# A change to a kernel

A Trainium2 kernel in Tile. Each change is traced through the code before it is run; then its result is given, and at the end why.

## The inputs

From the reference program:

~~~python
D_MODEL = 1024
BATCH = 1
SEQ = 256
DEPTH = 2
CHUNK = 64
QBLOCK = 128
MIX_WIDTH = D_MODEL
HEAD_DIM = 64
CONV_WIDTH = MIX_WIDTH // 4
CONV_K = 3
ATT_WIDTH = (MIX_WIDTH - CONV_WIDTH) // 2
DSA_HEADS = ATT_WIDTH // HEAD_DIM
CHK_HEADS = ATT_WIDTH // HEAD_DIM
ROPE_DIM = HEAD_DIM // 4
ROPE_THETA = 500000.0
IDX_HEADS = 8
IDX_DIM = 32
IDX_ROPE_DIM = IDX_DIM // 4
TOPK_MAX = 256
BAND_CHUNKS = 8
REL_CLIP = 128
REL_SIZE = (CHUNK - 1) + REL_CLIP + 1
MEM_LEN = 256
MEM_HEADS = 4
MEM_HEAD_DIM = D_MODEL // MEM_HEADS
D_FF = 4 * D_MODEL
LN_EPS = 1e-5
ALPHA = (2.0 * DEPTH) ** 0.25
BETA = (8.0 * DEPTH) ** -0.25
IN_SIZES = (CONV_WIDTH, CONV_WIDTH, CONV_WIDTH,
            DSA_HEADS * HEAD_DIM, HEAD_DIM, HEAD_DIM,
            IDX_HEADS * IDX_DIM, IDX_DIM, IDX_HEADS,
            CHK_HEADS * HEAD_DIM, CHK_HEADS * HEAD_DIM, CHK_HEADS * HEAD_DIM)
IN_WIDTH = sum(IN_SIZES)
DEPTH_2 = 4
N_MIXERS = 3
PLE_DIM = 256
EPS = 1e-6
N_NORMS = 5
RET_HEADS = 4
def setup_inputs(seed=0):
    out = dict(first_inputs(seed))
    for name, value in second_inputs(seed + 1).items():
        if name != "x":
            out[name + "_2"] = value
    return out
def setup_inputs(seed=0):
    import zlib
    import numpy as np
    out = dict(_drawn_inputs(seed))
    spreads = {}
    factors = {'gm_ln_b_2': 8.0}
    for name, (base, spread) in spreads.items():
        noise = np.random.default_rng([zlib.crc32(name.encode()), seed]).standard_normal(out[name].shape)
        drawn = base * np.exp(spread * noise) if base else spread * noise
        out[name] = __import__('jax').numpy.asarray(drawn.astype(out[name].dtype))
    for name, factor in factors.items():
        out[name] = (out[name] * factor).astype(out[name].dtype)
    return out
~~~

## The kernel

This version passes the check below. Parts that the changes do not touch are left out, as marked.

~~~python
import math
from contextlib import ExitStack
import concourse.bass as bass
import concourse.tile as tile
from concourse import mybir
from concourse._compat import with_exitstack
F32 = mybir.dt.float32
F32R = mybir.dt.float32r
I32 = mybir.dt.int32
AF = mybir.ActivationFunctionType
ALU = mybir.AluOpType
AX = mybir.AxisListType
P = 128
D = 1024
ALPHA = 4.0 ** 0.25
IALPHA = 1.0 / ALPHA
LN_EPS = 1e-5
EPS = 1e-6
NEG = -1e30
LAG = 2
STEPS = 1
LAGS = {"A": 1, "B": 1, "cq": 1, "ck": 1, "cv": 1, "F": 1, "H": 1, "mo": 4, "ff1": 4, "ff2": 3,
        "rq": 4, "rk": 4, "rv": 1, "rg": 1, "dq": 1, "dk": 1, "dv": 1, "gv": 3, "gu": 1,
        "fg": 5, "fu": 5, "fo": 4, "pg": 5}
SPLIT_AHEAD = 1
LOAD_AHEAD = 6
WBUFS = 14
DEFER = (1, 1, 1, 1, 1, 1, 1, 1)
MKV = {(0, 0): "M", (0, 1): "M", (0, 2): "M", (0, 3): (0, 0), (1, 0): (0, 2), (1, 1): "M", (1, 2): "M", (1, 3): (1, 0)}
PU = "tr"
RBUFS = 5
BANKS = {"pj": ("pj", 2), "tr": ("tr", 2), "acc": ("pa{t}", 2), "at": ("pa{t}", 2)}
EB = ("E", 2)
ETB = ("ET", 2)
XBUFS = 4
BACK, CUT = 1, 3
HI_ENG = "s"
LO_ENG = "v"
CB_W = 2 * 2 * 128 + 4 + 4 + 4 * 128
# ... lines 40 to 47 left out
):
    nc = tc.nc
    V, S, G, T = nc.vector, nc.scalar, nc.gpsimd, nc.tensor
    const = ctx.enter_context(tc.tile_pool(name="const", bufs=1))
    wr = ctx.enter_context(tc.tile_pool(name="wr", bufs=RBUFS))
    wp = ctx.enter_context(tc.tile_pool(name="wp", bufs=WBUFS))
    sb = ctx.enter_context(tc.tile_pool(name="sb", bufs=1))
    sm = ctx.enter_context(tc.tile_pool(name="sm", bufs=2))
    ps = ctx.enter_context(tc.tile_pool(name="ps", bufs=2, space=bass.MemoryType.PSUM))
    dr = ctx.enter_context(tc.tile_pool(name="dr", bufs=XBUFS, space=bass.MemoryType.DRAM))
    tiles = {}
    shared = {}
    def order_of(n):
        seq = [("in", 0)]
        for j in range(1, n):
            seq.append(("in", j))
            if j < n - 2:
                seq.append(("out", j - 1))
        return seq + [("out", j) for j in range(max(n - 3, 0), n)]
    plan = []
    def colblock(key, mat, c0, n, gain=None):
        v = mat.rearrange("(k p) n -> p k n", p=P)
        for i in range(4):
            plan.append((key + (i,), "w", [P, 2, n], v[:, 2 * i:2 * i + 2, c0:c0 + n],
                         gain and (gain[0], gain[1], 2 * i)))
    def rowblock(key, mat, kts):
        v = mat.rearrange("(k p) n -> p k n", p=P)
        for i, k in enumerate(kts):
            plan.append((key + (i,), "w", [P, 1, D], v[:, k:k + 1, :], None))
    def aux(key, tag, shape, src):
        plan.append((key, tag, shape, src, None))
    def bcast_row(ap2d):
        n = ap2d.shape[-1]
        return ap2d.broadcast(0, P) if hasattr(ap2d, "broadcast") else ap2d.partition_broadcast(P)
    def memory_blocks(l, pos):
        return [j for j in range(4) if MKV[l, j] == pos]
    def fill(l, which):
        for m in range(2):
            for j in memory_blocks(m, (l, which)):
                colblock(("mkv", m, j), w_mkv[m], 512 * j, 512)
    MIXG = [("A", 1152, 424), ("B", 768, 384), ("cq", 1576, 384), ("ck", 1960, 384),
            ("cv", 2344, 384), ("F", 0, 512), ("H", 512, 256)]
    MIXK = [0, 1, 5, 6, 7, 2, 3, 4]
# ... lines 91 to 119 left out
    FG = [(512 * j, min(512, 2816 - 512 * j)) for j in range(6)]
    for i in range(4):
        if i % 3 == 0:
# ... lines 123 to 127 left out
            for what, h in order_of(4):
                if what == "in":
                    colblock(("rv", i, h), ret_in[r], 2048 + 512 * h, 512, (i, 0))
                    colblock(("rg", i, h), ret_in[r], 4096 + 512 * h, 512, (i, 0))
                else:
# ... lines 133 to 172 left out
    BUFS = {"big8": 2, "grow": 1, "kv": 4}
    def load(limit):
        while state["load"] < len(plan) and wnum[plan[state["load"]][0]] <= limit:
# ... lines 176 to 178 left out
            if tag == "w":
                t_ = wr.tile([P, 1024], F32, tag="wraw", name=nm)
# ... lines 181 to 183 left out
            else:
                t_ = sb.tile(shape, F32, tag=tag, name=nm, bufs=BUFS[tag])
                nc.sync.dma_start(t_, src)
                tiles[key] = t_
    def split(limit):
        while state["split"] < len(weights) and state["split"] <= limit:
# ... lines 190 to 197 left out
            for i in range(2):
                h_ = wp.tile([P, 512], F32R, tag="wh", name="wh")[:, :step]
                l_ = wp.tile([P, 512], F32R, tag="wl", name="wl")[:, :step]
                r_ = raw[:, i * step:(i + 1) * step]
                tiles[key].append((h_, l_))
                if gain:
                    gc = ngc[:, gain[0], gain[1], gain[2] + i:gain[2] + i + 1]
                    if he == "s":
                        S.activation(h_, r_, AF.Copy, scale=gc)
                    else:
                        V.tensor_scalar(out=h_, in0=r_, scalar1=gc, scalar2=None, op0=ALU.mult)
                    V.scalar_tensor_tensor(out=l_, in0=r_, scalar=gc, in1=h_.bitcast(F32), op0=ALU.mult,
                                           op1=ALU.subtract)
                else:
                    copy(he, h_, r_)
                    (V if le == "v" else G).tensor_tensor(out=l_, in0=r_, in1=h_.bitcast(F32), op=ALU.subtract)
    def load_rows(src, t, tag):
        r = []
        for h in range(2):
            a = sb.tile([P, 512], F32, tag=f"{tag}{t}", name="row", bufs=2)
            nc.sync.dma_start(a, src[t * P:(t + 1) * P, 512 * h:512 * h + 512])
            r.append(a)
        return r
    tab = const.tile([P, P + 8], F32, name="tab")
# ... lines 222 to 227 left out
    pos_i = const.tile([P, 2], I32, name="pos_i")
    nc.sync.dma_start(pos_i, positions.rearrange("o (t p) -> p (o t)", p=P))
    lnc = const.tile([P, 2, 3, 2, 8], F32, name="lnc")
    ngc = const.tile([P, 4, 3, 8], F32, name="ngc")
    gbs = const.tile([P, 8], F32, name="gbs")
    cwc = const.tile([P, 2, 2, 3], F32, name="cwc")
    def load_columns():
        nc.sync.dma_start(lnc, ln_cols)
        with nc.allow_non_contiguous_dma(reason="a few words a partition"):
            for l in range(2):
                for c in range(2):
                    nc.sync.dma_start(cwc[:, l, c, :], conv_w[l, :, c * P:(c + 1) * P].rearrange("j p -> p j"))
        nc.sync.dma_start(ngc, ng_cols)
        nc.sync.dma_start(gbs, gm_bs)
    identr = const.tile([P, P], F32R, name="identr")
    V.tensor_copy(identr, ident)
    mhalf = const.tile([P, 1], F32, name="mhalf")
    G.memset(mhalf, -0.5)
    def bank(kind, t, shape, nm):
        tag, n = BANKS[kind]
        return ps.tile(shape, F32, tag=tag.format(t=t), name=nm, bufs=n)
    def transpose4(t, srcs, nm, kind="tr"):
        p = bank(kind, t, [P, 4, P], nm)
        for i, s in enumerate(srcs):
            T.transpose(p[:, i, :], s, ident)
        return p
    def copy(eng, o, i):
        if eng == "s":
            S.copy(o, i)
        else:
            V.tensor_copy(o, i)
    def rsqrt(dst, var_eps):
        G.tensor_tensor(out=dst, in0=var_eps, in1=mhalf, op=ALU.pow)
    def small(shape, nm):
        return sm.tile(shape, F32, tag=nm, name=nm,
                       bufs=1 if nm[:-1] in ("rope", "bn", "gst", "dex") else 2)
    class Parts:
        def __init__(self):
            self.banks = []
        def hi(self, k):
            return self.banks[k // 4][0][:, k % 4, :]
        def lo(self, k):
            return self.banks[k // 4][1][:, k % 4, :]
    def newbank(t):
        return tuple(sb.tile([P, 4, P], F32R, tag=f"h{t}", name=f"part{t}", bufs=8) for _ in range(2))
    def cut(bank, sl, src, scale=1.0, rows=slice(0, P), hi_eng="s"):
        hi, lo = bank[0][rows, sl, :], bank[1][rows, sl, :]
        if scale == 1.0:
            copy(hi_eng, hi, src)
            V.tensor_tensor(out=lo, in0=src, in1=hi.bitcast(F32), op=ALU.subtract)
        else:
            S.activation(hi, src, AF.Copy, scale=scale)
            V.scalar_tensor_tensor(out=lo, in0=src, scalar=scale, in1=hi.bitcast(F32), op0=ALU.mult,
                                   op1=ALU.subtract)
    def mm3(outs, xh, xl, ws, start, stop):
        n = len(outs)
        for a, b, s0, s1 in ((xh, 0, start, False), (xh, 1, False, False), (xl, 0, False, stop)):
            for i in range(n):
                T.matmul(outs[i], a, ws[i][b], start=s0, stop=s1)
# ... lines 287 to 289 left out
    def flush(t):
        while later[t]:
            later[t].pop(0)()
        for d in due[t]:
            d[0] -= 1
        while due[t] and due[t][0][0] <= 0:
            due[t].pop(0)[1]()
        for _ in range(STEPS):
            if behind[t] and next(behind[t][0], True):
                behind[t].pop(0)
    def drain(t):
        while behind[t]:
            if next(behind[t][0], True):
                behind[t].pop(0)
    def defer(t, on, fn):
        if on:
            later[t].append(fn)
        else:
            fn()
    def trip(t, src, nkk):
        w = 32 * nkk
        xt = sb.tile([P, 512], F32, tag=ETB[0].format(t=t), name="xt", bufs=ETB[1])[:, :4 * w]
        V.transpose(xt.rearrange("p (q k a) -> p q k a", q=4, a=32), src.rearrange("p (k q a) -> p q k a", q=4, a=32))
        d_ = dr.tile([4, 32, 4, P], F32, tag=f"xd{t}", name="xd")
        dv = d_.rearrange("q a i e -> (q a i e)")[0:P * 4 * w].rearrange("(q a i e) -> q a i e", q=4, a=32, i=4)
        for i in range(4):
            nc.sync.dma_start(dv[:, :, i, :].rearrange("q a e -> a q e"),
                              xt[32 * i:32 * i + 32, :].rearrange("a (q e) -> a q e", q=4))
        return dv.rearrange("q a i e -> (q a) (i e)")
    def put_off(t, n, f):
        due[t].append([n, f])
        due[t].sort(key=lambda d: d[0])
    def turn_to(t, src, nkk, dst):
        back = trip(t, src, nkk)
        if len(dst.shape) == 3:
            put_off(t, BACK, lambda: nc.sync.dma_start(src, back))
            put_off(t, CUT, lambda: S.copy(dst.rearrange("p k (i b) -> p k i b", b=32),
                                           src.rearrange("p (i k b) -> p k i b", i=4, b=32)))
        else:
            put_off(t, BACK, lambda: nc.sync.dma_start(dst.rearrange("p i k b -> p (i k b)"), back))
    def turn_by_dma(t, src, nkk, parts, j, square=None, at=CUT):
# ... lines 331 to 333 left out
        def fin():
            bank = parts.banks[j] = newbank(t)
            zv = z.rearrange("p (i k b) -> p k i b", i=4, k=nkk)
            hi, lo = (x[:, 0:nkk, :].rearrange("p k (i b) -> p k i b", i=4) for x in bank)
            if square:
                f = sb.tile([P, 4, P], F32, tag=f"tq{t}", name="ffT", bufs=2)
                S.activation(f[:, 0:nkk, :].rearrange("p k (i b) -> p k i b", i=4), zv, AF.Square, scale=square)
                cut(bank, slice(0, nkk), f[:, 0:nkk, :])
            else:
                S.copy(hi, zv)
                V.tensor_tensor(out=lo, in0=zv, in1=hi.bitcast(F32), op=ALU.subtract)
        put_off(t, at, fin)
    def proj(t, xT, key, n, kind="pj"):
        p = bank(kind, t, [P, 512], "pj")
        for i in range(4):
            w = yield key + (i,)
            for kk in range(2):
                k = 2 * i + kk
                mm3([p[:, :n]], xT.hi(k), xT.lo(k), [w[kk]], k == 0, k == 7)
            flush(t)
        return p
    def newacc(t):
        return [bank("acc", t, [P, 512], f"acc{h}") for h in range(2)]
    def outproj(t, acc, key, nk, xT, k0, first, last, res=None):
        for i in range(nk):
# ... lines 359 to 361 left out
            if last and i == nk - 1:
                for h in range(2):
                    mm3(acc[h:h + 1], xT.hi(k), xT.lo(k), ws[h:h + 1], first and i == 0, True)
            else:
                mm3(acc, xT.hi(k), xT.lo(k), ws, first and i == 0, False)
            if res is not None and i == 0:
                for kk in range(8):
# ... lines 369 to 372 left out
    PI = math.pi
    TWO_PI = 2 * PI
# ... lines 375 to 380 left out
    MAGIC = 1.5 * 2.0 ** 23
    c16 = const.tile([P, 2, 16], F32, name="c16")
    s16 = const.tile([P, 2, 16], F32, name="s16")
    c8 = const.tile([P, 2, 8], F32, name="c8")
    s8 = const.tile([P, 2, 8], F32, name="s8")
    def rotary_tables():
        posf = const.tile([P, 2], F32, name="posf")
        V.tensor_copy(posf, pos_i)
        tmp = sb.tile([P, 4, 2, 8], F32, tag=EB[0].format(t=0), name="angles", bufs=EB[1])
        ang, kq, khi, angc = (tmp[:, i] for i in range(4))
        for t in range(2):
            V.tensor_scalar(out=ang[:, t, :], in0=freq, scalar1=posf[:, t:t + 1], scalar2=None, op0=ALU.mult)
        def rnd(dst, src, scale):
            V.tensor_scalar(out=dst, in0=src, scalar1=scale, scalar2=MAGIC, op0=ALU.mult, op1=ALU.add)
            V.tensor_scalar(out=dst, in0=dst, scalar1=-MAGIC, scalar2=None, op0=ALU.add)
        def flat(a):
            return a.rearrange("p t f -> p (t f)")
        def madd(dst, a, c, b):
            V.scalar_tensor_tensor(out=flat(dst), in0=flat(a), scalar=c, in1=flat(b), op0=ALU.mult, op1=ALU.add)
        rnd(kq, ang, 1.0 / TWO_PI)
        rnd(khi, kq, 2.0 ** -12)
        V.tensor_scalar(out=khi, in0=khi, scalar1=2.0 ** 12, scalar2=None, op0=ALU.mult)
        V.tensor_tensor(out=kq, in0=kq, in1=khi, op=ALU.subtract)
        for pc in pieces:
            madd(ang, khi, -pc, ang)
# ... lines 406 to 409 left out
        V.tensor_scalar(out=angc, in0=ang, scalar1=PI / 2, scalar2=None, op0=ALU.add)
        V.tensor_scalar(out=kq, in0=angc, scalar1=PI, scalar2=-TWO_PI, op0=ALU.is_gt, op1=ALU.mult)
        V.tensor_tensor(out=angc, in0=angc, in1=kq, op=ALU.add)
        LIM = 3.1415925
# ... lines 414 to 418 left out
        V.tensor_scalar(out=s16[:, :, 0:8], in0=s16[:, :, 8:16], scalar1=-1.0, scalar2=None, op0=ALU.mult)
# ... lines 420 to 422 left out
    def rope(v, nh, half, c, s, t):
        a = small([P, 9, 16], "ropea")[:, :nh, :2 * half]
        b = small([P, 9, 16], "ropeb")[:, :nh, :2 * half]
        cbx = c[:, t:t + 1, :].to_broadcast([P, nh, 2 * half])
        V.tensor_tensor(out=a, in0=v[:, :, 0:2 * half], in1=cbx, op=ALU.mult)
        V.tensor_tensor(out=b[:, :, 0:half], in0=v[:, :, half:2 * half],
                        in1=s[:, t:t + 1, 0:half].to_broadcast([P, nh, half]), op=ALU.mult)
        V.tensor_tensor(out=b[:, :, half:], in0=v[:, :, 0:half],
                        in1=s[:, t:t + 1, half:].to_broadcast([P, nh, half]), op=ALU.mult)
        V.tensor_tensor(out=v[:, :, 0:2 * half], in0=a, in1=b, op=ALU.add)
    def softmax_bank(t, src, nh, nkt, sums=None, maxs=None, normalise=True, e=None):
        nm_ = maxs if maxs is not None else small([P, 4], f"nmx{t}")[:, :nh]
        V.tensor_reduce(out=nm_, in_=src, axis=AX.X, op=ALU.max, negate=True)
        su = sums if sums is not None else small([P, 4], f"sume{t}")[:, :nh]
        if e is None:
            e = sb.tile([P, 512], F32, tag=EB[0].format(t=t), name="E", bufs=EB[1])
# ... lines 439 to 449 left out
    def turn_bank(t, e, nh):
        pt = transpose4(t, [e[:, i * P:(i + 1) * P] for i in range(4)], "ptp", "at")
        et = sb.tile([P, 4, P], F32, tag=ETB[0].format(t=t), name="ET", bufs=ETB[1])
        return pt, et, et.rearrange("p (h k) q -> p h k q", h=nh)
    def transposed(t, rows, hi_eng="s"):
        xT = Parts()
        for b in range(2):
            p = transpose4(t, [rows[b][:, i * P:(i + 1) * P] for i in range(4)], "xTp")
            xT.banks.append(newbank(t))
            cut(xT.banks[b], slice(0, 4), p, hi_eng=hi_eng)
        return xT
    def layer_norm(t, l, which, acc, last):
# ... lines 462 to 465 left out
        V.bn_aggr(out=mv, in_=st_)
        ve = small([P, 1], f"ve{t}")
        V.tensor_scalar(out=ve, in0=mv[:, 1:2], scalar1=LN_EPS / ALPHA ** 2, scalar2=None, op0=ALU.add)
        rs = small([P, 1], f"rs{t}")
        rsqrt(rs, ve)
        if last:
            h_ = sb.tile([P, D], F32, tag=f"x{t}", name=f"x{t}")
            gb = tiles[("lnGB",)]
            for h in range(2):
                sl = slice(512 * h, 512 * h + 512)
                V.tensor_scalar(out=h_[:, sl], in0=acc[h], scalar1=mv[:, 0:1], scalar2=rs[:, 0:1],
                                op0=ALU.subtract, op1=ALU.mult)
                V.tensor_tensor(out=h_[:, sl], in0=h_[:, sl], in1=gb[:, 0, sl], op=ALU.mult)
                V.tensor_tensor(out=h_[:, sl], in0=h_[:, sl], in1=gb[:, 1, sl], op=ALU.add)
            return h_
        nm = small([P, 1], f"nm{t}")
        V.scalar_tensor_tensor(out=nm, in0=mv[:, 0:1], scalar=-1.0, in1=rs, op0=ALU.mult, op1=ALU.mult)
        xT = Parts()
        for h in range(2):
            z = sb.tile([P, 512], F32, tag=f"rA{t}", name="z", bufs=2)
            xf = sb.tile([P, 4, P], F32, tag=f"rB{t}", name="xf", bufs=2)
            p = bank("tr", t, [P, 4, P], "xTp")
            xT.banks.append(newbank(t))
            for c in range(2):
                sl = slice(256 * c, 256 * c + 256)
                if c:
                    S.activation(z[:, sl], acc[h][:, sl], AF.Identity, bias=nm[:, 0:1], scale=rs[:, 0:1])
                else:
                    V.tensor_scalar(out=z[:, sl], in0=acc[h][:, sl], scalar1=mv[:, 0:1], scalar2=rs[:, 0:1],
                                    op0=ALU.subtract, op1=ALU.mult)
                for i in (2 * c, 2 * c + 1):
                    k = 4 * h + i
# ... lines 498 to 502 left out
    def rms_scale(t, srcs, nm):
        ms = small([P, 2], f"ms{t}")
        for b in range(2):
            jk = sb.tile([P, 512], F32, tag=f"rA{t}", name="junk", bufs=2)
            S.activation(jk, srcs[b], AF.Square, scale=1.0 / 32.0, accum_out=ms[:, b:b + 1])
        me = small([P, 1], f"me{t}")
        V.scalar_tensor_tensor(out=me, in0=ms[:, 0:1], scalar=EPS, in1=ms[:, 1:2], op0=ALU.add, op1=ALU.add)
        rs = small([P, 1], f"{nm}{t}")
        rsqrt(rs, me)
        return rs
    def prenorm(t, h):
        hT = transposed(t, [h[:, 0:512], h[:, 512:1024]])
        rs = rms_scale(t, [h[:, 0:512], h[:, 512:1024]], "rsp")
        return hT, rs
    def postnorm(t, acc, h, i, which):
        gr = tiles[("ng", i, which)]
        zs = []
        rs = rms_scale(t, acc, "rsq")
        for b in range(2):
            z = sb.tile([P, 512], F32, tag=f"rB{t}", name="z", bufs=2)
            V.tensor_tensor(out=z, in0=acc[b], in1=gr[:, 512 * b:512 * b + 512], op=ALU.mult)
            zs.append(z)
        for b in range(2):
            sl = slice(512 * b, 512 * b + 512)
            V.scalar_tensor_tensor(out=h[:, sl], in0=zs[b], scalar=rs[:, 0:1], in1=h[:, sl],
                                   op0=ALU.mult, op1=ALU.add)
    def get2(key, shape, tag, bufs=1):
        if key not in shared:
            shared[key] = sb.tile(shape, F32, tag=tag, name="_".join(str(s) for s in key), bufs=bufs)
        return shared[key]
    memLo = sb.tile([P, 2, 8, P], F32R, tag="big8", name="memLo", bufs=2)
    memT = {}
    def memory_rows(t):
        rows = tiles[("memr", t)]
        m_ = Parts()
        mh = sb.tile([P, 8, P], F32R, tag=f"x{t}", name=f"memHi{t}")
        for b in range(2):
            p = transpose4(t, [rows[:, (4 * b + i) * P:(4 * b + i + 1) * P] for i in range(4)], "mTp")
            m_.banks.append((mh[:, 4 * b:4 * b + 4, :], memLo[:, t, 4 * b:4 * b + 4, :]))
            cut(m_.banks[b], slice(0, 4), p)
        memT[t] = m_
    def mixer(t, l, xT):
# ... lines 545 to 551 left out
        DQ = sb.tile([P, 512], F32, tag=f"rA{t}", name="DQ", bufs=2)
        I = sb.tile([P, 296], F32, tag=f"U{t}", name="I", bufs=3)
        S.copy(I, pA[:, 128:424])
        V.tensor_copy(DQ[:, 384:448], pA[:, 0:64])
        dv = get2(("dv", l, t), [P, 64], f"dv{t}")
        V.tensor_copy(dv, pA[:, 64:128])
        rope(I[:, 0:288].rearrange("p (h d) -> p h d", d=32), 9, 4, c8, s8, t)
        iws = small([P, 8], f"iws{t}")
        V.tensor_scalar(out=iws, in0=I[:, 288:296], scalar1=8.0 ** -0.5, scalar2=None, op0=ALU.mult)
        ik4 = sb.tile([P, 4, 32], F32, tag=f"rB{t}", name="ik4", bufs=2)
        V.tensor_copy(ik4, I[:, 256:288].rearrange("p (o d) -> p o d", o=1).to_broadcast([P, 4, 32]))
        p = transpose4(t, [I[:, 0:128], I[:, 128:256], ik4.rearrange("p a d -> p (a d)")], "iqp")
        iqT = sb.tile([P, 2, P], F32, tag=f"tq{t}", name="iqT", bufs=2)
        S.copy(iqT, p[:, 0:2, :])
        ikT = get2(("ikT", l), [P, 256], "ikT")
        S.copy(ikT[:, own], p[:, 2, :])
        pB = yield from proj(t, xT, ("B", l), 384)
        S.copy(DQ[:, 0:384], pB[:, 0:384])
        rope(DQ[:, 0:448].rearrange("p (h d) -> p h d", d=64), 7, 8, c16, s16, t)
        V.tensor_copy(DQ[:, 448:512], DQ[:, 384:448])
        p = transpose4(t, [DQ[:, i * P:(i + 1) * P] for i in range(4)], "dqp")
        dqT = sb.tile([P, 3, P], F32, tag=f"tq{t}", name="dqT", bufs=2)
        S.copy(dqT, p[:, 0:3, :])
        dkT = get2(("dkT", l), [P, 256], "dkT")
        S.copy(dkT[:, own], p[:, 3, :])
        score = sb.tile([P, 256], F32, tag=f"sc{t}", name="score")[:, :nk]
        for b0 in (0, 2):
# ... lines 579 to 583 left out
            for b in range(2):
                rv = sb.tile([P, 2, nk], F32, tag=EB[0].format(t=t), name="rl", bufs=EB[1])
                S.activation(rv, ips[b], AF.Relu)
                for i in range(2):
                    h = b0 + b + 4 * i
                    if h == 0:
                        V.tensor_scalar(out=score, in0=rv[:, i, :], scalar1=iws[:, 0:1], scalar2=None, op0=ALU.mult)
                    else:
                        V.scalar_tensor_tensor(out=score, in0=rv[:, i, :], scalar=iws[:, h:h + 1], in1=score,
                                               op0=ALU.mult, op1=ALU.add)
        G.memset(score[0:64, nk - 64:nk], -3e38)
# ... lines 595 to 598 left out
        V.tensor_scalar(out=score, in0=score, scalar1=-3.4e38, scalar2=NEG, op0=ALU.is_gt, op1=ALU.mult)
        def six_heads(qT, kT_of, vs, bias_of, place):
            for pair in ([[0, 2, 4], [1, 3, 5]],) if t == 0 else ([[0, 2], [1, 3]], [[4], [5]]):
# ... lines 602 to 609 left out
                for b, hs in enumerate(pair):
                    ss = sb.tile([P, 512], F32, tag=EB[0].format(t=t), name="ss", bufs=EB[1])
# ... lines 612 to 628 left out
                for b in range(2):
                    pt = transpose4(t, [es[b][:, i * P:(i + 1) * P] for i in range(n * nkt)], "ptp", "at")
                    et = sb.tile([P, 4, P], F32, tag=ETB[0].format(t=t), name="ET", bufs=ETB[1])
                    copy("s" if b else "v", et[:, :n * nkt, :], pt[:, :n * nkt, :])
                    turned.append((pt, et))
                yield
# ... lines 635 to 637 left out
                    for i, h in enumerate(hs):
                        for kt in range(nkt):
                            T.matmul(pt[r:r + 64, i, :], vs(kt, h), et[:, i * nkt + kt, :],
                                     start=(kt == 0), stop=(kt == nkt - 1))
                    i = 0
                    while i < n:
                        bk, c = place(hs[i] // 2)
                        m = 1
                        while i + m < n and place(hs[i + m] // 2) == (bk, c + m):
                            m += 1
                        cut(yT.banks[bk], slice(c, c + m), pt[r:r + 64, i:i + m, :], IALPHA, rows=slice(r, r + 64))
                        i += m
                yield
        pq = yield from proj(t, xT, ("cq", l), 384)
        cq = sb.tile([P, 512], F32, tag=f"rB{t}", name="cq", bufs=2)
        S.copy(cq[:, :384], pq[:, :384])
        cqT = sb.tile([P, 3, P], F32, tag=f"tq{t}", name="cqT", bufs=2)
        def turn(src, dst, nm):
            p = transpose4(t, [src[:, i * P:(i + 1) * P] for i in range(3)], nm)
            S.copy(dst, p[:, 0:3, :])
        defer(t, DEFER[6], lambda: turn(cq, cqT, "cqp"))
        if l == 0:
            defer(t, DEFER[6], lambda: memory_rows(t))
        pk = yield from proj(t, xT, ("ck", l), 384)
        ck = sb.tile([P, 512], F32, tag=f"rB{t}", name="ck", bufs=2)
        S.copy(ck[:, :384], pk[:, :384])
        ckT = get2(("ckT", l), [P, 3, 256], "kv", 4)
        defer(t, DEFER[6], lambda: turn(ck, ckT[:, :, own], "ckp"))
        behind[t].append(six_heads(dqT, lambda h, r: dkT[r:r + 64, :nk], lambda kt, h: shared[("dv", l, kt)],
                                   lambda hs: score.rearrange("p (o k) -> p o k", o=1).to_broadcast([P, len(hs), nk]),
                                   lambda j: divmod(5 + j, 4)))
        pv = yield from proj(t, xT, ("cv", l), 384)
        cv = get2(("cv", l, t), [P, 384], f"U{t}", 3)
        S.copy(cv, pv[:, :384])
        BT = tiles[("BT", l)]
        pF = yield from proj(t, xT, ("F", l), 512)
        cf = sb.tile([P, 512], F32, tag=f"rB{t}", name="cf", bufs=2)
        S.copy(cf, pF)
        behind[t].append(six_heads(cqT, lambda h, r: ckT[r:r + 64, h // 2, :nk],
                  lambda kt, h: shared[("cv", l, kt)][:, 64 * h:64 * h + 64],
                  lambda hs: BT[:, hs[0]:hs[-1] + 1:2, 256 - nk:256], lambda j: divmod(2 + j, 4)))
        pH = yield from proj(t, xT, ("H", l), 256)
        V.tensor_tensor(out=cf[:, 256:512], in0=cf[:, 256:512], in1=pH[:, 0:256], op=ALU.mult)
        cu = get2(("cu", l), [P, 772], "grow", 1)
        ut = cu[:, 0:516].rearrange("p (c n) -> p c n", c=2)
        gt = cu[:, 516:772].rearrange("p (c n) -> p c n", c=2)
        o = P * t
        def turn_conv():
            p = transpose4(t, [cf[:, i * P:(i + 1) * P] for i in range(4)], "ycp")
            if t == 0:
                G.memset(ut[:, :, 0:2], 0.0)
            S.copy(ut[:, :, o + 2:o + P + 2], p[:, 2:4, :])
            S.copy(gt, p[:, 0:2, :])
        def taps():
            y = cf[:, 0:256].rearrange("p (c n) -> p c n", c=2)
            for c in range(2):
                V.tensor_scalar(out=y[:, c, :], in0=ut[:, c, o:o + P], scalar1=cwc[:, l, c, 0:1], scalar2=None, op0=ALU.mult)
                for j in (1, 2):
                    V.scalar_tensor_tensor(out=y[:, c, :], in0=ut[:, c, o + j:o + P + j], scalar=cwc[:, l, c, j:j + 1],
                                           in1=y[:, c, :], op0=ALU.mult, op1=ALU.add)
            V.tensor_tensor(out=y, in0=y, in1=gt, op=ALU.mult)
            cut(yT.banks[0], slice(0, 2), y, IALPHA)
        due[t].append([1, turn_conv])
        due[t].append([2, taps])
        due[t].sort(key=lambda d: d[0])
        mems = memory_blocks(l, "M")
        for j in mems[:1]:
            yield from memory_block(t, l, j)
        for j in mems[1:]:
            yield from memory_block(t, l, j)
        drain(t)
        acc = newacc(t)
        yield from outproj(t, acc, ("mix", l), 8, yT, 0, True, True, xT)
        return acc
    def memory_block(t, l, j):
        own = slice(t * P, (t + 1) * P)
        p = yield from proj(t, memT[t], ("mkv", l, j), 512)
        if j < 2:
            r_ = sb.tile([P, 512], F32, tag=f"rB{t}", name="mk", bufs=2)
            S.copy(r_, p)
            kT = get2(("mkT", l, j), [P, 8, 4, 32], "kv", 4)
            turn_to(t, r_, 4, kT[:, 4 * t:4 * t + 4])
        else:
            vv = get2(("mv", l, t), [P, D], "kv", 4)
            S.copy(vv[:, 512 * (j - 2):512 * (j - 1)], p)
    def fillers(t, l, which):
        for m in range(2):
            for j in memory_blocks(m, (l, which)):
                yield from memory_block(t, m, j)
    def cross(t, l, xT):
        qT = []
        oT = Parts()
        for j in range(2):
            p = yield from proj(t, xT, ("mq", l, j), 512)
            q = sb.tile([P, 512], F32, tag=f"rA{t}", name="mqr", bufs=2)
            if j:
                V.tensor_scalar(out=q, in0=p, scalar1=0.0625, scalar2=None, op0=ALU.mult)
            else:
                S.mul(q, p, 0.0625)
            pt = transpose4(t, [q[:, i * P:(i + 1) * P] for i in range(4)], "mqp")
            qT.append(sb.tile([P, 4, P], F32, tag=f"tq{t}", name="mqT", bufs=2))
            copy("s" if j else "v", qT[j], pt)
        for b in range(2):
            kT = shared[("mkT", l, b)]
            sp = bank("at", t, [P, 2, 256], "msp")
            for i in range(2):
                for c in range(2):
                    T.matmul(sp[:, i, :].rearrange("p (i b) -> p i b", b=32), qT[b][:, 2 * i + c, :], kT[:, :, 2 * i + c, :],
                             start=(c == 0), stop=(c == 1))
            pt, et, ev = turn_bank(t, softmax_bank(t, sp, 2, 2), 2)
            copy("v", et, pt)
            o = pt
            for i in range(2):
                for c in range(2):
                    c0 = 512 * b + 256 * i + 128 * c
                    for kt in range(2):
                        T.matmul(o[:, 2 * i + c, :], shared[("mv", l, kt)][:, c0:c0 + P], ev[:, i, kt, :],
                                 start=(kt == 0), stop=(kt == 1))
            oT.banks.append(newbank(t))
            cut(oT.banks[b], slice(0, 4), o, IALPHA)
        acc = newacc(t)
        yield from outproj(t, acc, ("mo", l), 8, oT, 0, True, True, xT)
        return acc
    def mlp(t, l, xT):
        acc = newacc(t)
        fT = Parts()
        for what, j in order_of(8):
            if what == "in":
                p = yield from proj(t, xT, ("ff1", l, j), 512)
                r_ = sb.tile([P, 512], F32, tag=f"rA{t}", name="ffr", bufs=2)
                V.tensor_scalar(out=r_, in0=p, scalar1=0.0, scalar2=None, op0=ALU.max)
                fT.banks.append(None)
                turn_by_dma(t, r_, 4, fT, j, IALPHA ** 0.5)
            else:
                yield from outproj(t, acc, ("ff2", l, j), 4, fT, 4 * j, j == 0, j == 7, xT if j == 0 else None)
        return acc
    def scaled(t, rs, c, nm):
        r = small([P, 1], f"{nm}{t}")
        V.tensor_scalar(out=r, in0=rs, scalar1=c, scalar2=None, op0=ALU.mult)
        return r
    def retention(t, i, hT, rs):
        own = slice(t * P, (t + 1) * P)
        nt = t + 1
        rc_sb = tiles[("cb", i)]
        rcos = rc_sb[:, 0:256].rearrange("p (t f) -> p t f", t=2)
        rsin = rc_sb[:, 256:512].rearrange("p (t f) -> p t f", t=2)
        qdec = rc_sb[:, 512:516]
        kdec = rc_sb[:, 516:520]
        rmask = rc_sb[:, 520:1032].rearrange("p (h n) -> p h n", h=4)
        sq = small([P, 4], f"sq{t}")
        V.tensor_scalar(out=sq, in0=qdec, scalar1=rs[:, 0:1], scalar2=None, op0=ALU.mult)
        sk = scaled(t, rs, 1.0 / 16.0, "sk")
        hr = scaled(t, rs, 0.5, "hr")
        cbx = rcos[:, t:t + 1, :].to_broadcast([P, 4, P])
        sbx = rsin[:, t:t + 1, :].to_broadcast([P, 4, P])
        qT = [sb.tile([P, 4, 4, 32], F32, tag=f"tq{t}", name="rqT", bufs=2) for _ in range(2)]
        for nm in ("rq", "rk"):
            for j in range(2):
                p = yield from proj(t, hT, (nm, i, j), 512)
                xs = sb.tile([P, 4, P], F32, tag=f"rA{t}", name="rxs", bufs=2)
                xf = xs.rearrange("p a f -> p (a f)")
                if nm == "rq":
                    for k in range(2):
                        S.activation(xf[:, 256 * k:256 * k + 256], p[:, 256 * k:256 * k + 256], AF.Copy,
                                     scale=sq[:, 2 * j + k:2 * j + k + 1])
                else:
                    S.activation(xf, p, AF.Copy, scale=sk[:, 0:1])
                b = sb.tile([P, 4, P], F32, tag=f"rB{t}", name="rb", bufs=2)
                V.tensor_tensor(out=b, in0=xs, in1=sbx, op=ALU.mult)
                V.tensor_tensor(out=xs, in0=xs, in1=cbx, op=ALU.mult)
                xv = xs.rearrange("p (h c) f -> p h c f", c=2)
                bv = b.rearrange("p (h c) f -> p h c f", c=2)
                V.tensor_tensor(out=xv[:, :, 0, :], in0=xv[:, :, 0, :], in1=bv[:, :, 1, :], op=ALU.subtract)
                V.tensor_tensor(out=xv[:, :, 1, :], in0=xv[:, :, 1, :], in1=bv[:, :, 0, :], op=ALU.add)
                turn_to(t, xf, 4, qT[j] if nm == "rq" else get2(("rkT", i, j), [P, 2, 4, P], "kv", 4)[:, t])
        acc = newacc(t)
        oT = Parts()
        for what, h in order_of(4):
            if what == "in":
                p = yield from proj(t, hT, ("rv", i, h), 512)
                vv = get2(("rv", i, h, t), [P, 512], f"U{t}", 3)
                S.activation(vv, p, AF.Copy, scale=rs[:, 0:1])
                kT = shared[("rkT", i, h // 2)]
                sp = bank("tr", t, [P, 2, P], "rsp")
                for c in range(nt):
                    kt = t - c
                    for d in range(2):
                        f = 2 * (h % 2) + d
                        T.matmul(sp[:, c, :].rearrange("p (i b) -> p i b", b=32), kT[:, kt, f, :],
                                 qT[h // 2][:, :, f, :], start=(d == 0), stop=(d == 1))
                sm_ = sb.tile([P, 2, P], F32, tag=f"sc{t}", name="rsm")
                V.tensor_tensor(out=sm_[:, 0, :], in0=sp[:, 0, :], in1=rmask[:, h, :], op=ALU.mult)
                if t:
                    V.tensor_scalar(out=sm_[:, 1, :], in0=sp[:, 1, :], scalar1=kdec[:, h:h + 1], scalar2=None,
                                    op0=ALU.mult)
                pg = yield from proj(t, hT, ("rg", i, h), 512)
                th = sb.tile([P, 512], F32, tag=f"rA{t}", name="rth", bufs=2)
                S.activation(th, pg, AF.Tanh, scale=hr[:, 0:1])
                V.scalar_tensor_tensor(out=th, in0=th, scalar=1.0, in1=pg, op0=ALU.add, op1=ALU.mult)
                y = bank("tr", t, [P, 512], "ry")
                for c in range(nt):
                    T.matmul(y, sm_[:, c, :], shared[("rv", i, h, t - c)], start=(c == 0), stop=(c == nt - 1))
                o = sb.tile([P, 512], F32, tag=f"rB{t}", name="ro", bufs=2)
                ms = small([P, 1], f"rms{t}")
                S.activation(o, y, AF.Square, scale=1.0 / math.sqrt(512.0), accum_out=ms)
                V.tensor_scalar(out=ms, in0=ms, scalar1=EPS, scalar2=None, op0=ALU.add)
                rr = small([P, 1], f"rrr{t}")
                rsqrt(rr, ms)
                V.tensor_tensor(out=rr, in0=rr, in1=hr, op=ALU.mult)
                V.scalar_tensor_tensor(out=o, in0=y, scalar=rr[:, 0:1], in1=th, op0=ALU.mult, op1=ALU.mult)
                oT.banks.append(None)
                turn_by_dma(t, o, 4, oT, h)
            else:
                yield from outproj(t, acc, ("ro", i, h), 4, oT, 4 * h, h == 0, h == 3)
        return acc
    def dilated(t, hT, rs):
        own = slice(t * P, (t + 1) * P)
        nkt = t + 1
        nk = P * nkt
        hpb = 4 // nkt
        sq = scaled(t, rs, 0.125, "sk")
        oT = Parts()
        def attend(BT, qT, kT, vv, us, mx, sm_):
            firsts = [0, 1] if t == 0 else [0, 1, 4, 5]
            for b0 in range(0, len(firsts), 2):
                sps = [bank("at", t, [P, 512], "dsp").rearrange("p (h k) -> p h k", h=hpb) for _ in range(2)]
                for i in range(hpb):
                    for b in range(2):
                        h = firsts[b0 + b] + 2 * i
                        r = 64 * (h % 2)
                        T.matmul(sps[b][:, i, :].rearrange("p (i b) -> p i b", b=32), qT[r:r + 64, h // 2, :],
                                 kT[r:r + 64, 0:4 * nkt, h // 2, :], start=True, stop=True)
                sls = [slice(h0, h0 + 2 * hpb - 1, 2) for h0 in firsts[b0:b0 + 2]]
                es = []
                for b in range(2):
                    ss = sb.tile([P, 512], F32, tag=EB[0].format(t=t), name="ss", bufs=EB[1])
                    ssv = ss.rearrange("p (h k) -> p h k", h=hpb)
                    V.tensor_tensor(out=ssv, in0=sps[b], in1=BT[:, sls[b], 256 - nk:256], op=ALU.add)
                    es.append(softmax_bank(t, ssv, hpb, nkt, sums=sm_[:, sls[b]], maxs=mx[:, sls[b]],
                                           normalise=False, e=ss))
                yield
                turned = []
                for b in range(2):
                    turned.append(turn_bank(t, es[b], hpb))
                    copy("s" if b else "v", turned[b][1], turned[b][0])
                yield
                for b, (pt, et, ev) in enumerate(turned):
                    for i in range(hpb):
                        h = firsts[b0 + b] + 2 * i
                        for kt in range(nkt):
                            T.matmul(pt[:, i, 0:64], ev[:, i, kt, :], vv[:, kt, 64 * h:64 * h + 64],
                                     start=(kt == 0), stop=(kt == nkt - 1))
                    copy("v" if b else "s", us[:, sls[b], :], pt[:, 0:hpb, 0:64])
                yield
        def join(hf, U, mall, sall):
            mn = small([P, 8], f"dmn{t}")
            V.tensor_tensor(out=mn, in0=mall[:, 0, :], in1=mall[:, 1, :], op=ALU.min)
            V.tensor_tensor(out=mn, in0=mn, in1=mall[:, 2, :], op=ALU.min)
            V.tensor_tensor(out=mall, in0=mn.rearrange("p (o h) -> p o h", o=1).to_broadcast([P, 3, 8]),
                            in1=mall, op=ALU.subtract)
            eall = small([P, 3, 8], f"dex{t}")
            S.activation(eall, mall, AF.Exp)
            V.tensor_tensor(out=sall, in0=sall, in1=eall, op=ALU.mult)
            den = small([P, 8], f"dden{t}")
            V.tensor_tensor(out=den, in0=sall[:, 0, :], in1=sall[:, 1, :], op=ALU.add)
            V.tensor_tensor(out=den, in0=den, in1=sall[:, 2, :], op=ALU.add)
            V.reciprocal(den, den)
            V.tensor_tensor(out=eall, in0=eall, in1=den.rearrange("p (o h) -> p o h", o=1).to_broadcast([P, 3, 8]),
                            op=ALU.mult)
            for g in range(3):
                V.tensor_tensor(out=U[g], in0=U[g],
                                in1=eall[:, g, :].rearrange("p (h o) -> p h o", o=1).to_broadcast([P, 8, 64]),
                                op=ALU.mult)
                if g:
                    V.tensor_tensor(out=U[0], in0=U[0], in1=U[g], op=ALU.add)
            uf = U[0].rearrange("p h d -> p (h d)")
            yield
            pt = transpose4(t, [uf[:, k * P:(k + 1) * P] for k in range(4)], "dop")
            oT.banks.append(newbank(t))
            cut(oT.banks[hf], slice(0, 4), pt)
        for hf in range(2):
            U = []
            mall = small([P, 3, 8], f"dmx{t}")
            sall = small([P, 3, 8], f"dsm{t}")
            for g in range(3):
                p = yield from proj(t, hT, ("dq", hf, g), 512)
                r_ = sb.tile([P, 512], F32, tag=f"rA{t}", name="dqr", bufs=2)
                S.activation(r_, p, AF.Copy, scale=sq[:, 0:1])
                qT = sb.tile([P, 4, P], F32, tag=f"tq{t}", name="ddqT", bufs=2)
                turn_to(t, r_, 4, qT)
                p = yield from proj(t, hT, ("dk", hf, g), 512)
                r_ = sb.tile([P, 512], F32, tag=f"rB{t}", name="dkr", bufs=2)
                S.activation(r_, p, AF.Copy, scale=rs[:, 0:1])
                kT = get2(("ddkT", hf, g), [P, 8, 4, 32], "kv", 4)
                turn_to(t, r_, 4, kT[:, 4 * t:4 * t + 4])
                p = yield from proj(t, hT, ("dv", hf, g), 512)
                vv = get2(("ddv", hf, g), [P, 2, 512], "kv", 4)
                S.activation(vv[:, t, :], p, AF.Copy, scale=rs[:, 0:1])
                us = sb.tile([P, 8, 64], F32, tag=f"U{t}", name="dUs", bufs=3)
                U.append(us)
                behind[t].append(attend(tiles[("db", hf, g)], qT, kT, vv, us, mall[:, g, :], sall[:, g, :]))
            behind[t].append(join(hf, U, mall, sall))
        drain(t)
        acc = newacc(t)
        for hf in range(2):
            yield from outproj(t, acc, ("do", hf), 4, oT, 4 * hf, hf == 0, hf == 1)
        return acc
    def gmlp(t, hT, rs):
        if t == 0:
            ws = tiles[("gws",)]
            G.affine_select(out=ws, in_=ws, pattern=[[0, 8], [-1, P]], compare_op=ALU.is_ge, fill=0.0, base=0,
                            channel_multiplier=1)
            wsT = sb.tile([P, 8, P], F32, tag="kv", name="wsT", bufs=4)
            for b in range(2):
                pt = transpose4(t, [ws[:, 4 * b + k, :] for k in range(4)], "wsp")
                V.tensor_copy(wsT[:, 4 * b:4 * b + 4, :], pt)
            shared["wsT"] = wsT
        wsT = shared["wsT"]
        st_ = small([P, 4, 6], f"gst{t}")
        vs = []
        for j in range(4):
            p = yield from proj(t, hT, ("gv", j), 512)
            tag, nb = (f"U{t}", 3) if j < 3 else (EB[0].format(t=t), EB[1])
            v = sb.tile([P, 512], F32, tag=tag, name="gvr", bufs=nb)
            S.activation(v, p, AF.Gelu, scale=rs[:, 0:1])
            V.bn_stats(out=st_[:, j, :], in_=v)
            vs.append(v)
        mv = small([P, 2], f"mv{t}")
        V.bn_aggr(out=mv, in_=st_)
        ve = small([P, 1], f"ve{t}")
        V.tensor_scalar(out=ve, in0=mv[:, 1:2], scalar1=EPS, scalar2=None, op0=ALU.add)
        r2 = small([P, 1], f"rs{t}")
        rsqrt(r2, ve)
        gg, gb = tiles[("gmg",)], tiles[("gmb",)]
        for j in range(4):
            sl = slice(512 * j, 512 * j + 512)
            V.tensor_scalar(out=vs[j], in0=vs[j], scalar1=mv[:, 0:1], scalar2=r2[:, 0:1],
                            op0=ALU.subtract, op1=ALU.mult)
            V.tensor_tensor(out=vs[j], in0=vs[j], in1=gg[:, sl], op=ALU.mult)
            (V if j == 0 else G).tensor_tensor(out=vs[j], in0=vs[j], in1=gb[:, sl], op=ALU.add)
        acc = newacc(t)
        oT = Parts()
        for what, j in order_of(4):
            if what == "in":
                p = yield from proj(t, hT, ("gu", j), 512)
                u = sb.tile([P, 512], F32, tag=f"rA{t}", name="gur", bufs=2)
                S.activation(u, p, AF.Gelu, scale=rs[:, 0:1])
                sp = bank("tr", t, [P, 2, 256], "gsp")
                o = sb.tile([P, 512], F32, tag=f"rB{t}", name="gor", bufs=2)
                for k in range(2):
                    g = 2 * j + k
                    T.matmul(sp[:, k, :], wsT[:, g, :], vs[j][:, 256 * k:256 * k + 256], start=True, stop=True)
                for k in range(2):
                    g = 2 * j + k
                    V.scalar_tensor_tensor(out=o[:, 256 * k:256 * k + 256], in0=sp[:, k, :], scalar=gbs[:, g:g + 1],
                                           in1=u[:, 256 * k:256 * k + 256], op0=ALU.add, op1=ALU.mult)
                oT.banks.append(None)
                turn_by_dma(t, o, 4, oT, j)
            else:
                yield from outproj(t, acc, ("go", j), 4, oT, 4 * j, j == 0, j == 3)
        return acc
    def swiglu(t, i, hT, rs):
        hr = scaled(t, rs, 0.5, "hr")
        sc = small([P, 1], f"fsc{t}")
        V.tensor_tensor(out=sc, in0=rs, in1=hr, op=ALU.mult)
        acc = newacc(t)
        fT = Parts()
        pT = shared[("pT", i, t)] = Parts()
        pT.banks.append(None)
        for what, j in order_of(6):
            if (what, j) == ("in", 3):
                pr = sb.tile([P, 256], F32, tag=f"sc{t}", name="pr")
                nc.sync.dma_start(pr, p2[i, t * P:(t + 1) * P, :])
            if (what, j) == ("in", 4):
                turn_by_dma(t, pr, 2, pT, 0, at=18)
            if what == "in":
                n = FG[j][1]
                nkk = n // P
                pg = yield from proj(t, hT, ("fg", i, j), n)
                th = sb.tile([P, 512], F32, tag=f"rA{t}", name="fth", bufs=2)[:, :n]
                S.activation(th, pg[:, :n], AF.Tanh, scale=hr[:, 0:1])
                V.scalar_tensor_tensor(out=th, in0=th, scalar=1.0, in1=pg[:, :n], op0=ALU.add, op1=ALU.mult)
                pu = yield from proj(t, hT, ("fu", i, j), n, PU)
                f = sb.tile([P, 512], F32, tag=f"rB{t}", name="ffu", bufs=2)[:, :n]
# ... lines 1022 to 1027 left out
    def embedding(t, i):
        pT = shared.pop(("pT", i, t))
        pp = [bank("pj", t, [P, 512], "pep") for _ in range(2)]
        yield from outproj(t, pp, ("pp", i), 2, pT, 0, True, True)
        e = []
        for h in range(2):
            e.append(sb.tile([P, 512], F32, tag=f"tq{t}", name="embh", bufs=2))
            S.activation(e[h], pp[h], AF.Copy, scale=0.5)
        return e
    def gate(t, i, hT, rs, e, h):
        hr = scaled(t, rs, 0.5, "hr")
        for j in range(2):
            p = yield from proj(t, hT, ("pg", i, j), 512)
            th = sb.tile([P, 512], F32, tag=f"rA{t}", name="pth", bufs=2)
            S.activation(th, p, AF.Tanh, scale=hr[:, 0:1])
            sl = slice(512 * j, 512 * j + 512)
            V.scalar_tensor_tensor(out=th, in0=th, scalar=1.0, in1=e[j], op0=ALU.add, op1=ALU.mult)
            V.tensor_tensor(out=h[:, sl], in0=h[:, sl], in1=th, op=ALU.add)
            if i == 3:
                nc.sync.dma_start(out[t * P:(t + 1) * P, sl], h[:, sl])
# ... lines 1048 to 1079 left out
    def step(t, n):
        assert want[t] == order[n], (want[t], order[n])
        want[t] = gens[t].send(tiles[order[n]]) if n + 1 < len(order) else _finish(gens[t], tiles[order[n]])
# ... lines 1083 to 1097 left out
def _finish(gen, value):
    try:
        gen.send(value)
    except StopIteration:
        return None
    raise AssertionError("more blocks asked for than planned")
def _constants():
# ... lines 1105 to 1107 left out
    ca = np.concatenate([np.eye(P, dtype=f), np.tile(freq, (P, 1))], 1)
# ... lines 1109 to 1120 left out
def _bucket():
    import numpy as np
    f = np.float32
    dist = np.arange(256)
    d = np.maximum(dist, 1).astype(f)
    large = 16 + (np.log(d / f(16)) / f(math.log(2048 / 16)) * f(16)).astype(np.int32)
    return np.where(dist < 16, dist, np.minimum(large, 31))
# ... lines 1128 to 1169 left out
def kernel(**inputs):
# ... lines 1171 to 1177 left out
    for name, a in _layout({k: _np.asarray(v) for k, v in inputs.items()}).items():
        a = _np.ascontiguousarray(a)
        arrays[f"in_{name}_dram"] = a
        args[name] = nc.dram_tensor(f"in_{name}_dram", a.shape, _mybir.dt.from_np(a.dtype), kind="ExternalInput").ap()
    out = nc.dram_tensor("out_0_dram", (256, D), _mybir.dt.float32, kind="ExternalOutput").ap()
# ... lines 1183 to 1187 left out
~~~

## The check

Each version is built for the chip and then run in the instruction-level simulator with its race detector on. The run must end, and the outputs must be finite and agree with the reference within bounds. A version can fail by a data race, a semaphore race, a deadlock, NaN or inf, wrong values, a read of memory that it has not written, or a refusal by the build. The simulator fills memory that was never written with NaN and refuses most reads of bytes that still belong to an earlier tile. Tile gives a tile its slot at its first write; tiles of one tag take their slots in the order in which the code first writes them, while other ready work may be reordered; a deadlock over slots is found when the kernel is built.

## Change 1, to the kernel above

~~~diff
--- before.py
+++ after.py
@@ -815,8 +815,12 @@
         for what, h in order_of(4):
             if what == "in":
                 p = yield from proj(t, hT, ("rv", i, h), 512)
-                vv = get2(("rv", i, h, t), [P, 512], f"U{t}", 3)
-                S.activation(vv, p, AF.Copy, scale=rs[:, 0:1])
+                vh = sb.tile([P, 512], F32R, tag=f"U{t}", name="rvh", bufs=3)
+                vl = sb.tile([P, 512], F32R, tag=EB[0].format(t=t), name="rvl", bufs=EB[1])
+                shared[("rv", i, h, t)] = (vh, vl)
+                S.activation(vh, p, AF.Copy, scale=rs[:, 0:1])
+                V.scalar_tensor_tensor(out=vl, in0=p, scalar=rs[:, 0:1], in1=vh.bitcast(F32), op0=ALU.mult,
+                                       op1=ALU.subtract)
                 kT = shared[("rkT", i, h // 2)]
                 sp = bank("tr", t, [P, 2, P], "rsp")
                 for c in range(nt):
@@ -830,13 +834,17 @@
                 if t:
                     V.tensor_scalar(out=sm_[:, 1, :], in0=sp[:, 1, :], scalar1=kdec[:, h:h + 1], scalar2=None,
                                     op0=ALU.mult)
+                sp_ = sb.tile([P, 2, 2, P], F32R, tag=EB[0].format(t=t), name="rsp2", bufs=EB[1])
+                S.copy(sp_[:, 0, 0:nt, :], sm_[:, 0:nt, :])
+                V.tensor_tensor(out=sp_[:, 1, 0:nt, :], in0=sm_[:, 0:nt, :], in1=sp_[:, 0, 0:nt, :].bitcast(F32),
+                                op=ALU.subtract)
                 pg = yield from proj(t, hT, ("rg", i, h), 512)
                 th = sb.tile([P, 512], F32, tag=f"rA{t}", name="rth", bufs=2)
                 S.activation(th, pg, AF.Tanh, scale=hr[:, 0:1])
                 V.scalar_tensor_tensor(out=th, in0=th, scalar=1.0, in1=pg, op0=ALU.add, op1=ALU.mult)
                 y = bank("tr", t, [P, 512], "ry")
                 for c in range(nt):
-                    T.matmul(y, sm_[:, c, :], shared[("rv", i, h, t - c)], start=(c == 0), stop=(c == nt - 1))
+                    mm3([y], sp_[:, 0, c, :], sp_[:, 1, c, :], [shared[("rv", i, h, t - c)]], c == 0, c == nt - 1)
                 o = sb.tile([P, 512], F32, tag=f"rB{t}", name="ro", bufs=2)
                 ms = small([P, 1], f"rms{t}")
                 S.activation(o, y, AF.Square, scale=1.0 / math.sqrt(512.0), accum_out=ms)
~~~

### Trace

1. The hunks, in order.
 - Hunk 1 (`retention`, "in" branch, after the `rv` projection) removes the `get2` tile `("rv", i, h, t)`, F32 [P, 512] on tag `U{t}` with 3 slots. It adds `vh`, F32R [P, 512] on `U{t}` with 3 slots, and `vl`, F32R [P, 512] on tag `EB[0].format(t=t)` with `EB[1]` slots. The pair is stored in `shared` under the old key. `vh` is written by ScalarE and `vl` by VectorE from PSUM `p`.
 - Hunk 2a adds `sp_`, F32R [P, 2, 2, P], on the same tag `EB[0].format(t=t)`. Its hi half comes from `S.copy` of `sm_`, its lo half from a VectorE subtract.
 - Hunk 2b replaces the fp32 matmul into `y` (PSUM tag `tr`) by `mm3` with the hi/lo pairs.

2. Names and shapes. `mm3(outs, xh, xl, ws, start, stop)` reads `ws[i][b]`. The call passes `[shared[("rv", i, h, t - c)]]`, so `ws[0][0]` is `vh` and `ws[0][1]` is `vl`. Each is [P, 512], matching `y` [P, 512]. The stationary operands `sp_[:, 0, c, :]` and `sp_[:, 1, c, :]` are [P, 128]. The key is stored as a tuple before any reader: for c = 0 the same pass stores it, and for t = 1, c = 1 thread 0 stores `("rv", i, h, 0)`. The printed `retention` has no other reader of the key. Names and shapes agree.

3. Accumulation flags. For t = 0, nt = 1, so `mm3` gets start True and stop True: hi·hi with start, hi·lo with neither, lo·hi with stop. For t = 1, c = 0 gives start True, stop False and c = 1 gives start False, stop True. That makes six matmuls into one 2 KiB bank, with the only start on the first. The Trainium skill's PSUM page says that a matmul without the first flag adds where the bit is set. All six cover the same columns and partitions, so the sum is complete: hi·hi + hi·lo + lo·hi for each c.

4. Operand legality. `V.scalar_tensor_tensor(out=vl, in0=p, scalar=rs[:, 0:1], in1=vh.bitcast(F32), ...)` has one PSUM tensor input, `p`, and one SBUF input. Both added subtracts write SBUF. `S.copy(sp_[:, 0, 0:nt, :], sm_[:, 0:nt, :])` is SBUF to SBUF, all 128 partitions. The F32R outputs have the form that `cut` writes. No GpSimd instruction is added, so none touches PSUM.

5. Is any part of `sp_` read unwritten? For t = 0 only index 0 of the third dimension is written in each half, and c runs over 0 only. For t = 1, `if t:` writes `sm_[:, 1, :]` before `sp_` is made, and `0:nt` covers 0 and 1. Every byte read has a writer.

6. Space. `vl` is 512·4 = 2048 bytes per partition and `sp_` is 2·2·128·4 = 2048 bytes. Tag E already holds [P, 512] F32 tiles with the same slot count, so nothing grows. `vh` replaces a tile of equal size on `U{t}`.

7. Which tag do `vl` and `sp_` share? The constant reads `EB = ("E", 2)`. The string holds no `{t}`, so `"E".format(t=0)` and `"E".format(t=1)` are both `"E"`. There are 2 slots for both threads together. The tag `U{t}`, in contrast, is separate per thread.

8. Lifetimes on tag E for one head, say h = 0.
 - `vl0` (thread 0): written after its `rv` projection, read by thread 0's `mm3` at c = 0, then by thread 1's `mm3` at c = 1 through `shared[("rv", i, 0, 0)]`.
 - `sp0` (thread 0): written before its `rg` projection, last read by thread 0's `mm3`.
 - `vl1` (thread 1): first read by thread 1's `mm3` at c = 0.
 - `sp1` (thread 1): read by both c = 0 and c = 1 of thread 1.
 The old code kept the shared value on `U{t}` and used `sm_` on `sc{t}` directly, so no cross-thread lifetime touched E here.

9. Can two slots carry this? Take the kindest order: `vl0` in slot 0, `sp0` in slot 1. Thread 0's `mm3` needs `vl0`, `vh` and `sp0`, all present, so it completes and slot 1 frees. `vl1` takes slot 1. Next comes `sp1`, whose first write is `S.copy(sp_[:, 0, 0:nt, :], ...)`. Slot 0 holds `vl0`, whose last reader is thread 1's `mm3` at c = 1, with `sp_[:, 0, 1, :]` as stationary operand. Slot 1 holds `vl1`, whose reader is thread 1's `mm3` at c = 0, with `sp_[:, 0, 0, :]`. Both readers need `sp1`. `sp1` waits for a slot, and each slot waits for a matmul that reads `sp1`.

10. Could another interleaving of the threads avoid it? If thread 1's `vl1` is first written before `sp0`, the slots hold `vl0` and `vl1`, and `sp0` waits. `vl1` cannot be released without `sp1`, which is later still on the tag. If thread 0 runs ahead to h = 1, its new `vl` only adds a long-lived tile. In every order thread 1's c = 1 group needs `vl0`, and its c = 0 group, which goes to `y` first in code order, needs `vl1`. `sp1` must exist beside both, and `vl1` and `sp1` are each made before either group. Three live tiles against two slots holds whatever the lag in the unseen `thread` lines.

11. Could reordering ready work help? The waiting matmuls are not ready, because their operand `sp1` has no slot. Swapping the c groups would break the order of writes to `y`, and the c = 1 group needs `sp1` as well. Nothing breaks the cycle.

12. Does `U{t}` add a problem? For each h one `vh` replaces one `get2` tile per thread, with the same `y` matmuls as readers plus the subtract that makes `vl`, and 3 slots. That rotation is as before.

13. Weighing. Arithmetic, flags, shapes, operand placement and space close. The one fault is the slot cycle on tag `E` at the first retention head of thread 1: `vl0`, `vl1` and `sp1` must be live together in 2 slots. It holds for every schedule and arises while slots are assigned, before any value is computed. The forecast is a deadlock found when the kernel is built.

Verdict before the run: it deadlocks (chance of passing: 3 in 100).

### Result

The version deadlocked.

~~~text
DeadlockException: Deadlock detected!
Tile ng_0_1_12680 (needed by I-12681, InstDMACopy from kernel.py::186) is waiting for a slot of tag 'grow' of pool 'sb' (bufs=1); all of that tag's slots are held by ng_0_0_10807.
Tile rsp2_9674 (needed by I-9675, InstTensorCopy from kernel.py::838) is waiting for a slot of tag 'E' of pool 'sb' (bufs=2); all of that tag's slots are held by rvl_9621, rvl_9663.
Tile pj_9893 (needed by I-9914, InstMatmult from kernel.py::286) is waiting for a slot of tag 'pj' (without tag= or offset=, a tile's tag is its name) of pool 'ps' (bufs=2); all of that tag's slots are held by pj_9760, pj_9815.
Tile wh_10096 (needed by I-10098, InstTensorCopy from kernel.py::256) is waiting for a slot of tag 'wh' (without tag= or offset=, a tile's tag is its name) of pool 'wp' (bufs=14); all of that tag's slots are held by wh_10032, wh_10036, wh_10049, wh_10053, wh_9867, wh_9871, wh_9906, wh_9910, wh_9944, wh_9948, wh_9966, wh_9970, wh_9988, wh_9992.
Tile rg_0_2_0_10094 (needed by I-10095, InstDMACopy from kernel.py::182) is waiting for a slot of tag 'wraw' of pool 'wr' (bufs=5); all of that tag's slots are held by ro_0_0_3_9942, rv_0_2_0_9964, rv_0_2_1_9986, rv_0_2_2_10030, rv_0_2_3_10047.
Tile db_0_1_13403 (needed by I-13404, InstDMACopy from kernel.py::186) is waiting for a slot of tag 'big8' of pool 'sb' (bufs=2); all of that tag's slots are held by cb_0_8795, db_0_0_13006.
If the tiles on a line above must be live at the same time, raise bufs= for their tag or give some of them another tag.
  line 1191, in kernel: with _tile.TileContext(nc) as tc:
~~~

## Trying a fix

Step 9 found this fault: `rsp2_9674` is its `sp1`, and `rvl_9621` and `rvl_9663`, holding both slots of `E`, are `vl0` and `vl1`. The cross-thread `vl` must leave `E`; `kv` has four 4096-byte slots, of which retention's `rkT` tiles take two.

~~~diff
--- before.py
+++ after.py
@@ -817,5 +817,7 @@
                 p = yield from proj(t, hT, ("rv", i, h), 512)
                 vh = sb.tile([P, 512], F32R, tag=f"U{t}", name="rvh", bufs=3)
-                vl = sb.tile([P, 512], F32R, tag=EB[0].format(t=t), name="rvl", bufs=EB[1])
+                if ("rvl", i, h) not in shared:
+                    shared[("rvl", i, h)] = sb.tile([P, 2, 512], F32R, tag="kv", name="rvl", bufs=4)
+                vl = shared[("rvl", i, h)][:, t, :]
                 shared[("rv", i, h, t)] = (vh, vl)
                 S.activation(vh, p, AF.Copy, scale=rs[:, 0:1])
~~~

One `kv` tile per head holds both threads' low parts, so two `rkT` and two `rvl` tiles fill four slots without growth. `E` keeps only `rsp2`, at most one per thread at a time. Head 2's `rvl` needs one of the four slots released; the readers of head 0's `rvl` do not depend on later heads. The risks are an unseen `kv` or `E` tile overlapping retention, and the numerical bounds, but both look small. Chance of passing: 86 in 100.

The patched version passed the check.

The pass confirms the cure: moving `rvl` to `kv` ends the slot cycle, and the unseen `kv` and `E` users did not conflict, though the patched version was not run on a chip. All of the change's arithmetic stays. Both threads' low parts of a head now share one tile and one release. Leaving `E` was not the only possible cure: a third `E` slot might also do, but it is untested here.

## Why change 1 failed

The deciding rule is the one behind the message's advice to raise `bufs=`: tiles that must be live together need that many slots of their tag. Before the change, the value that one thread keeps for the other lay on `U{t}`, which is separate per thread, and the matmul read `sm_` straight from `sc{t}`. So no tile in this part of `retention` held `E` while its reader waited for another tile of `E`.

On a chip. The build stops while the instructions are being ordered, so no program exists and nothing reaches a chip.

The trace in hindsight. The forecast was right. Steps 7 to 9 decided it, and the message shows the holding pattern that they derive. Step 10 did not rest on the unseen `thread` lines, since its argument holds for any lag. Step 13's "first retention head" is likely, but the message names neither head nor thread. The patched version keeps the `vh` tile, the `mm3` call and the flags, and `vl` keeps its shape as a slice, so the pass supports steps 2 to 5 within what the check sees.

To carry over. When a change adds tiles to a tag, count the tiles that must be live at once against its slots; where the tag's name is not split by thread, count both threads together. Include any tile that one thread stores for the other to read, and ask whether any of its readers needs another tile of the same tag.
